# A change to a kernel

A Trainium2 kernel in Tile for eight cores. Each change is traced through the code before it is run; then its result is given, and at the end why.

## The inputs

From the reference program:

~~~python
D_MODEL = 1024
BATCH = 1
SEQ = 1024
DEPTH = 1
MIX_WIDTH = D_MODEL
GMLP_WIDTH = MIX_WIDTH // 2
RWKV_WIDTH = MIX_WIDTH - GMLP_WIDTH
HEAD_DIM = 64
GMLP_HEADS = GMLP_WIDTH // HEAD_DIM
RWKV_HEADS = RWKV_WIDTH // HEAD_DIM
CHUNK = 128
DECAY_LORA = 32
ICLR_LORA = 32
GATE_LORA = 96
RWKV_PROJ = 3 * RWKV_WIDTH + DECAY_LORA + ICLR_LORA + GATE_LORA
IN_WIDTH = 2 * GMLP_WIDTH + RWKV_PROJ
N_GROUPS = 4
EXPERTS_PER_GROUP = 8
N_EXPERTS = N_GROUPS * EXPERTS_PER_GROUP
TOP_K = 2
EXPERT_HIDDEN = 512
MOE_BLOCK = 128
RMS_EPS = 1e-6
LN_EPS = 1e-5
GN_EPS = 64e-5
kernel_name = "hybrid_gmlp_rwkv7_hmoe_block"
~~~

The reference program's inputs, by name, type and shape, before any split over the cores:

~~~text
x: bfloat16 [1, 1024, 1024]
c: bfloat16 [1, 1024]
ada_w: bfloat16 [1, 1024, 6144]
ada_b: bfloat16 [1, 6144]
norm1_g: bfloat16 [1, 1024]
w_in: bfloat16 [1, 1024, 2720]
gmlp_ln_w: bfloat16 [1, 512]
gmlp_ln_b: bfloat16 [1, 512]
gmlp_ws: bfloat16 [1, 8, 128, 128]
gmlp_bs: bfloat16 [1, 8, 128]
rwkv_mu: bfloat16 [1, 1696]
rwkv_w0: bfloat16 [1, 512]
rwkv_w2: bfloat16 [1, 32, 512]
rwkv_a0: bfloat16 [1, 512]
rwkv_a2: bfloat16 [1, 32, 512]
rwkv_g2: bfloat16 [1, 96, 512]
rwkv_k_k: bfloat16 [1, 512]
rwkv_k_a: bfloat16 [1, 512]
rwkv_r_k: bfloat16 [1, 8, 64]
rwkv_gn_w: bfloat16 [1, 512]
rwkv_gn_b: bfloat16 [1, 512]
w_out: bfloat16 [1, 1024, 1024]
norm2_g: bfloat16 [1, 1024]
router_group_w: bfloat16 [1, 1024, 4]
router_group_b: bfloat16 [1, 4]
router_expert_w: bfloat16 [1, 1024, 32]
router_expert_b: bfloat16 [1, 32]
moe_w_gate: bfloat16 [1, 32, 1024, 512]
moe_w_up: bfloat16 [1, 32, 1024, 512]
moe_w_down: bfloat16 [1, 32, 512, 1024]
final_norm_g: bfloat16 [1024]
~~~

## The kernel

This version passes the check below. Parts that the changes do not touch are left out, as marked.

~~~python
import numpy as np
import ml_dtypes
import concourse.bass as bass
from concourse import mybir
from concourse.kernels.custom_comms.mesh import tile_mesh_allgather_device, tile_mesh_alltoall_device
BF, FH, F32, I32 = mybir.dt.bfloat16, mybir.dt.float16, mybir.dt.float32, mybir.dt.int32
U32 = mybir.dt.uint32
AF = mybir.ActivationFunctionType
OP = mybir.AluOpType
AX = mybir.AxisListType
RG = [list(range(8))]
EM05 = float(np.exp(-0.5))
CC = 38.8
YS = 2.0 ** -6
def input_shard_spec():
    col = (None, None, ("core_a", "core_b", "hbm"))
    return {"ada_w": col, "ada_b": (None, ("core_a", "core_b", "hbm"))}
def _consts():
    i = np.arange(128)
    I = np.eye(128)
    incl = (i[:, None] <= i[None, :]) * 1.0
    strict = (i[:, None] < i[None, :]) * 1.0
    lower = strict.T
    blk = (i[:, None] // 64 == i[None, :] // 64) * 1.0
    iota = np.broadcast_to(i[None, :], (128, 128))
    tok = i[:, None] + 128 * np.arange(8)[None, :]
    sel = np.zeros((128, 4, 128))
    hs = np.zeros((128, 4, 8))
# ... lines 29 to 36 left out
    for k, v in parts.items():
        off[k] = (o, v.shape[1])
        cols.append(v)
        o += v.shape[1]
    h = np.concatenate(cols, 1).astype(np.float16)
    b = np.concatenate([I, blk, hs.reshape(128, 32)], 1).astype(ml_dtypes.bfloat16)
    return h, off, b
def kernel(tc, ins, outs):
    nc = tc.nc
    V, S, G, PE, SY = nc.vector, nc.scalar, nc.gpsimd, nc.tensor, nc.sync
    out = outs[0]
    ch_np, off, cb_np = _consts()
    ch_d = nc.inline_tensor(ch_np, name="c_half")
    cb_d = nc.inline_tensor(cb_np, name="c_bf")
    bm_d = nc.inline_tensor(np.array([[0.0]] + [[1.0]] * 7, dtype=np.float32), name="c_bm")
    from contextlib import ExitStack
    with ExitStack() as es:
        cp = es.enter_context(tc.tile_pool(name="cp", bufs=1))
        wp = es.enter_context(tc.tile_pool(name="wp", bufs=1))
        dp = es.enter_context(tc.tile_pool(name="dp", bufs=1, space=bass.MemoryType.DRAM))
        ps1 = es.enter_context(tc.tile_pool(name="ps1", bufs=4, space=bass.MemoryType.PSUM))
        ps2 = es.enter_context(tc.tile_pool(name="ps2", bufs=2, space=bass.MemoryType.PSUM))
        def one(shape, dt=F32, name="one"):
            return ps1.tile(shape, dt, name=name, tag="one")
        def big(shape, dt=F32, name="big"):
            return ps2.tile(shape, dt, name=name, tag="big")
        def st(shape, dt, name, tag=None, bufs=None):
            kw = {}
            if tag:
                kw["tag"] = tag
            if bufs:
                kw["bufs"] = bufs
            return sp.tile(shape, dt, name=name, **kw)
        p1 = ExitStack()
        sp = p1.enter_context(tc.tile_pool(name="sp", bufs=1))
        pid_sp = SY.partition_id()
        pid_v = V.partition_id()
        adaw = wp.tile([128, 8, 768], BF, name="adaw", tag="hbuf", bufs=2)
        for hh in range(2):
            SY.dma_start(adaw[:, 4 * hh:4 * hh + 4, :], ins["ada_w"][0, 512 * hh:512 * hh + 512, :].rearrange("(kt p) f -> p kt f", p=128))
        xrow = cp.tile([128, 1024], BF, name="xrow")
        SY.dma_start(xrow[:], ins["x"][0, bass.ds(pid_sp * 128, 128), :])
        xb = st([1, 1024], BF, "xb", tag="xb")
        bidx = SY.snap((pid_sp * 128 + 1023) % 1024)
        SY.dma_start(xb[:], ins["x"][0, bass.ds(bidx, 1), :])
        bm = st([1, 1], F32, "bm")
        SY.dma_start(bm[:], bm_d[bass.ds(pid_sp, 1), :])
        CH = cp.tile([128, ch_np.shape[1]], FH, name="CH")
        S.dma_start(CH[:], ch_d[:, :])
        CB = cp.tile([128, 288], BF, name="CB")
        S.dma_start(CB[:], cb_d[:, :])
        def C(n):
            o, w = off[n]
            return CH[:, o:o + w]
        mh = cp.tile([128, 128], F32, name="mh")
        G.memset(mh[:], -0.5)
        selF = cp.tile([8, 512], F32, name="selF")
        V.tensor_copy(selF[:], C("sel")[0:8, :])
        def head_rsqrt(sqt, scale, eps, op, nm):
            hp = one([8, 128], F32, "hp")
            for i in range(4):
                PE.matmul(hp[:], CB[:, 256 + 8 * i:264 + 8 * i], sqt[:, i * 128:i * 128 + 128], start=i == 0, stop=i == 3)
            hs_ = st([8, 128], F32, "hs" + nm, tag="hs")
            V.tensor_scalar(hs_[:], hp[:], scale, eps, OP.mult, op)
            G.tensor_tensor(hs_[:], hs_[:], mh[0:8, :], OP.pow)
            bp_ = one([128, 512], F32, "hbp")
            for i in range(4):
                PE.matmul(bp_[:, i * 128:i * 128 + 128], selF[:, i * 128:i * 128 + 128], hs_[:], start=True, stop=True)
            return bp_
        identh, identb, blkb = C("I"), CB[:, 0:128], CB[:, 128:256]
        rows = cp.tile([128, 128], BF, name="rows")
        G.memset(rows[:], 0.0)
        ro, nrow = {}, 0
        for nm, ap, n in [("c", ins["c"][0], 8), ("adab", ins["ada_b"][0], 6), ("n1", ins["norm1_g"][0], 8),
                          ("n2", ins["norm2_g"][0], 8), ("mu", ins["rwkv_mu"][0], 12), ("w0", ins["rwkv_w0"][0], 4),
                          ("a0", ins["rwkv_a0"][0], 4), ("kk", ins["rwkv_k_k"][0], 4), ("ka", ins["rwkv_k_a"][0], 4),
                          ("rk", ins["rwkv_r_k"][0].rearrange("h d -> (h d)"), 4), ("gw", ins["rwkv_gn_w"][0], 4),
                          ("gb", ins["rwkv_gn_b"][0], 4)]:
            S.dma_start(rows[nrow:nrow + n, :], ap[0:n * 128].rearrange("(n p) -> n p", p=128))
            ro[nm] = nrow
            nrow += n
        S.dma_start(rows[nrow:nrow + 1, 0:64], ins["rwkv_mu"][0][1536:1600].rearrange("(n p) -> n p", n=1))
        ro["muw"] = nrow
        nrow += 1
        S.dma_start(rows[nrow:nrow + 1, 0:96], ins["rwkv_mu"][0][1600:1696].rearrange("(n p) -> n p", n=1))
        ro["mug"] = nrow
        nrow += 1
        tp = one([128, 128], BF, "tp")
        PE.transpose(tp[:], rows[:], identb)
        colv = cp.tile([128, 128], F32, name="colv")
        V.tensor_copy(colv[:], tp[:])
        cT = cp.tile([128, 8], BF, name="cT")
        V.tensor_copy(cT[:], tp[:, 0:8])
        def cv(n, k=1):
            return colv[:, ro[n]:ro[n] + k]
        win = wp.tile([128, 8, 2720], BF, name="win", tag="win")
        wsrc = ins["w_in"][0].rearrange("(kt p) f -> p kt f", p=128)
        for lo, hi in [(2560, 2720), (1536, 2048), (1024, 1536), (2048, 2560), (512, 1024), (0, 512)]:
            SY.dma_start(win[:, :, lo:hi], wsrc[:, :, lo:hi])
        lw2 = cp.tile([64, 512], BF, name="lw2")
        S.dma_start(lw2[0:32, :], ins["rwkv_w2"][0])
        S.dma_start(lw2[32:64, :], ins["rwkv_a2"][0])
        lg2 = cp.tile([96, 512], BF, name="lg2")
        S.dma_start(lg2[:], ins["rwkv_g2"][0])
        wst = st([128, 8, 128], BF, "wst")
        S.dma_start(wst[:], ins["gmlp_ws"][0].rearrange("h t s -> t h s"))
        bsr = cp.tile([8, 128], BF, name="bsr")
        S.dma_start(bsr[:], ins["gmlp_bs"][0])
        lnwb = st([128, 2, 512], BF, "lnwb", tag="xb")
        S.dma_start(lnwb[:, 0, :], ins["gmlp_ln_w"][0].partition_broadcast(128))
        S.dma_start(lnwb[:, 1, :], ins["gmlp_ln_b"][0].partition_broadcast(128))
        rw = cp.tile([128, 8, 36], BF, name="rw")
        S.dma_start(rw[:, :, 0:4], ins["router_group_w"][0].rearrange("(kt p) f -> p kt f", p=128))
        S.dma_start(rw[:, :, 4:36], ins["router_expert_w"][0].rearrange("(kt p) f -> p kt f", p=128))
        rb = cp.tile([128, 36], BF, name="rb")
        S.dma_start(rb[:, 0:4], ins["router_group_b"][0].partition_broadcast(128))
        S.dma_start(rb[:, 4:36], ins["router_expert_b"][0].partition_broadcast(128))
        fng = cp.tile([128, 1024], BF, name="fng")
        S.dma_start(fng[:], ins["final_norm_g"][:].partition_broadcast(128))
        wout = wp.tile([128, 8, 1024], BF, name="wout", tag="hbuf", bufs=2)
        SY.dma_start(wout[:], ins["w_out"][0].rearrange("(kt p) f -> p kt f", p=128))
        scr = st([128, 1024], BF, "scr")
        ss = st([128, 2], F32, "ss")
        S.activation(scr[:], xrow[:], AF.Square, accum_out=ss[:, 0:1])
        scr1 = st([1, 1024], BF, "scr1", tag="scr")
        ssb = st([1, 2], F32, "ssb")
        S.activation(scr1[:], xb[:], AF.Square, accum_out=ssb[:, 0:1])
        def rstd_of(dst, src, scale, eps):
            V.tensor_scalar(dst, src, scale, eps, OP.mult, OP.add)
            G.tensor_tensor(dst, dst, mh[0:dst.shape[0], 0:1], OP.pow)
        rs = st([128, 1], F32, "rs")
        rstd_of(rs[:], ss[:, 0:1], 1.0 / 1024, 1e-6)
# ... lines 169 to 172 left out
        xn = st([128, 1024], FH, "xn", tag="xn")
        V.tensor_scalar(xn[:], xrow[:], rs[:, 0:1], None, OP.mult)
        xtp = one([128, 8, 128], FH, "xtp")
        for kt in range(8):
            PE.transpose(xtp[:, kt, :], xn[:, kt * 128:kt * 128 + 128], identh)
        xtb = one([128, 8], F32, "xtb")
        for kt in range(8):
            PE.matmul(xtb[:, kt:kt + 1], xb[0:1, kt * 128:kt * 128 + 128], rsbh[:], start=True, stop=True)
        mps = one([128, 6], F32, "mps")
        for j in range(6):
            for kt in range(8):
                PE.matmul(mps[:, j:j + 1], adaw[:, kt, j * 128:j * 128 + 128], cT[:, kt:kt + 1], start=kt == 0, stop=kt == 7)
        mown = st([128, 6], F32, "mown")
        V.tensor_add(mown[:], mps[:], cv("adab", 6))
        mod = cp.tile([128, 8, 6], F32, name="mod")
        tile_mesh_allgather_device(tc, mod[:], mown[:], "R p f -> S p R f", replica_groups=RG)
        modf = mod[:].rearrange("p r f -> p (r f)")
        sh1, sc1, ga1, sh2, sc2, ga2 = [modf[:, 8 * i:8 * i + 8] for i in range(6)]
        A1 = st([128, 8], F32, "A1")
        V.scalar_tensor_tensor(A1[:], sc1, 1.0, cv("n1", 8), OP.add, OP.mult)
        hT = st([128, 8, 129], FH, "hT")
        hb0 = st([128, 8], F32, "hb0")
        V.tensor_mul(hb0[:], xtb[:], A1[:])
        sh1m = st([128, 8], F32, "sh1m")
        bmb = one([128, 1], F32, "bmb")
        onesf = st([1, 128], F32, "onesf")
        G.memset(onesf[:], 1.0)
        PE.matmul(bmb[:], onesf[:], bm[:], start=True, stop=True)
        bms = st([128, 1], F32, "bms")
        V.tensor_copy(bms[:], bmb[:])
        V.tensor_scalar(sh1m[:], sh1, bms[:, 0:1], None, OP.mult)
        V.tensor_add(hT[:, :, 0], hb0[:], sh1m[:])
        for kt in range(8):
            if kt % 2 == 0:
                V.tensor_scalar(hT[:, kt, 1:129], xtp[:, kt, :], A1[:, kt:kt + 1], sh1[:, kt:kt + 1], OP.mult, OP.add)
            else:
                S.activation(hT[:, kt, 1:129], xtp[:, kt, :], AF.Identity, bias=sh1[:, kt:kt + 1], scale=A1[:, kt:kt + 1])
        modh = st([128, 4, 8], FH, "modh")
        V.tensor_copy(modh[:, 0, :], ga1)
        V.scalar_tensor_tensor(modh[:, 1, :], sc2, 1.0, cv("n2", 8), OP.add, OP.mult)
        V.tensor_copy(modh[:, 2, :], sh2)
        V.tensor_copy(modh[:, 3, :], ga2)
        mum = st([128, 128], F32, "mum")
        V.tensor_scalar(mum[:], colv[:], -1.0, 1.0, OP.mult, OP.add)
        def zmix(dst, zp, mucol, n=128):
            t = st([128, 128], F32, "zt", tag="zt", bufs=3)
            S.activation(t[0:n, :], zp[0:n, 0:128], AF.Copy, scale=colv[0:n, mucol:mucol + 1])
            V.scalar_tensor_tensor(dst, zp[0:n, 1:129], mum[0:n, mucol:mucol + 1], t[0:n, :], OP.mult, OP.add)
        zl = big([128, 2, 256], F32, "zl")
        for i, (lo, w) in enumerate([(2560, 64), (2624, 96)]):
            for kt in range(8):
                PE.matmul(zl[0:w, i, 0:129], win[:, kt, lo:lo + w], hT[:, kt, :], start=kt == 0, stop=kt == 7)
        lor = st([128, 2, 128], F32, "lor")
        zmix(lor[0:64, 0, :], zl[:, 0, :], ro["muw"], 64)
        zmix(lor[0:96, 1, :], zl[:, 1, :], ro["mug"], 96)
        lorh = st([128, 2, 128], FH, "lorh")
        S.activation(lorh[0:32, 0, :], lor[0:32, 0, :], AF.Tanh)
        V.tensor_copy(lorh[32:64, 0, :], lor[32:64, 0, :])
        S.activation(lor[0:96, 1, :], lor[0:96, 1, :], AF.Tanh, scale=0.5)
        V.tensor_scalar(lorh[0:96, 1, :], lor[0:96, 1, :], 0.5, 0.5, OP.mult, OP.add)
        zs = {}
        for nm, base, mc in [("k", 1536, 4), ("r", 1024, 0), ("v", 2048, 8)]:
            zp = big([128, 4, 256], F32, "zp")
            for i in range(4):
                for kt in range(8):
                    PE.matmul(zp[:, i, 0:129], win[:, kt, base + i * 128:base + i * 128 + 128], hT[:, kt, :], start=kt == 0, stop=kt == 7)
            z = st([128, 4, 128], FH, "z" + nm)
            for i in range(4):
                zmix(z[:, i, :], zp[:, i, :], ro["mu"] + mc + i)
            zs[nm] = z
        zk, zr, zv_ = zs["k"], zs["r"], zs["v"]
        def fl(t):
            return t[:].rearrange("p a b -> p (a b)")
        half0 = st([128, 8], F32, "half0")
        V.tensor_scalar(half0[:], colv[:, ro["w0"]:ro["w0"] + 8], 0.5, None, OP.mult)
        wl = one([128, 4, 128], F32, "wl")
        for i in range(4):
            PE.matmul(wl[:, i, :], lw2[0:32, i * 128:i * 128 + 128], lorh[0:32, 0, :], start=True, stop=True)
        al = one([128, 4, 128], F32, "al")
        for i in range(4):
            PE.matmul(al[:, i, :], lw2[32:64, i * 128:i * 128 + 128], lorh[32:64, 0, :], start=True, stop=True)
        gl = one([128, 4, 128], F32, "gl")
        for i in range(4):
            PE.matmul(gl[:, i, :], lg2[:, i * 128:i * 128 + 128], lorh[0:96, 1, :], start=True, stop=True)
        sg = st([128, 4, 128], F32, "sg", tag="A")
        at = st([128, 4, 128], F32, "at")
        for i in range(4):
            S.activation(sg[:, i, :], wl[:, i, :], AF.Tanh, bias=half0[:, i:i + 1], scale=0.5)
            S.activation(at[:, i, :], al[:, i, :], AF.Tanh, bias=half0[:, 4 + i:5 + i], scale=0.5)
        V.tensor_scalar(fl(sg), fl(sg), 0.5, 0.5, OP.mult, OP.add)
        V.tensor_scalar(fl(at), fl(at), 0.5, 0.5, OP.mult, OP.add)
        gT = st([128, 4, 128], FH, "gT")
        S.copy(gT[:], gl[:])
        cs = st([128, 4, 129], F32, "cs", tag="F")
        V.memset(cs[:, :, 0:1], 0.0)
        for i in range(4):
            V.tensor_tensor_scan(cs[:, i, 1:129], C("ones"), sg[:, i, :], 0.0, OP.mult, OP.add)
        ccp = st([128, 2], F32, "ccp")
        G.memset(ccp[:, 0:1], CC)
        G.memset(ccp[:, 1:2], -CC)
        E0 = st([128, 4, 129], F32, "E0", tag="E")
        E1 = st([128, 4, 129], F32, "E1")
        E2 = st([128, 4, 128], F32, "E2", tag="D")
        S.activation(fl(E0), fl(cs), AF.Exp, scale=-EM05)
        S.activation(fl(E1), fl(cs), AF.Exp, scale=-EM05, bias=ccp[:, 0:1])
        S.activation(E2[:], cs[:, :, 1:129], AF.Exp, scale=EM05, bias=ccp[:, 1:2])
        eT1 = st([128, 4], F32, "eT1")
        V.tensor_copy(eT1[:], E1[:, :, 128])
        eT = st([128, 4], F32, "eT")
        V.tensor_copy(eT[:], E0[:, :, 128])
        def bc(nm):
            return cv(nm, 4).unsqueeze(2).to_broadcast([128, 4, 128])
        kkr = st([128, 4, 128], F32, "kkr", tag="B")
        V.tensor_mul(kkr[:], zk[:], bc("kk"))
        sq = st([128, 4, 128], BF, "sq")
        S.activation(sq[:], kkr[:], AF.Square)
        rn = head_rsqrt(fl(sq), 1.0, 1e-24, OP.max, "k")
        kk = st([128, 4, 128], F32, "kk")
        V.tensor_mul(fl(kk), fl(kkr), rn[:])
        km = st([128, 4, 128], F32, "km")
        for i in range(4):
            V.tensor_scalar(km[:, i, :], at[:, i, :], cv("ka", 4)[:, i:i + 1], mum[:, ro["ka"] + i:ro["ka"] + i + 1], OP.mult, OP.add)
        V.tensor_mul(km[:], km[:], zk[:])
        nb = st([128, 4, 128], F32, "nb", tag="F")
        V.scalar_tensor_tensor(fl(nb), fl(kk), -1.0, fl(at), OP.mult, OP.mult)
        AR = st([128, 4, 2, 128], BF, "AR")
        V.tensor_mul(AR[:, :, 0, :], kk[:], E1[:, :, 0:128])
        V.tensor_mul(AR[:, :, 1, :], zr[:], E1[:, :, 1:129])
        BT = st([128, 4, 128], BF, "BT")
        KT = st([128, 4, 128], BF, "KT")
        bE = st([128, 4, 128], F32, "bE", tag="A")
        V.tensor_mul(bE[:], nb[:], E2[:])
        kE = st([128, 4, 128], F32, "kE", tag="B")
        V.tensor_mul(kE[:], km[:], E2[:])
        S.copy(BT[:], bE[:])
        S.copy(KT[:], kE[:])
        At = st([128, 4, 128], FH, "At")
        Rt = st([128, 4, 128], FH, "Rt")
        G.tensor_mul(At[:], kk[:], E0[:, :, 0:128])
        G.tensor_mul(Rt[:], zr[:], E0[:, :, 1:129])
        Bs = st([128, 4, 128], FH, "Bs")
        Ks = st([128, 4, 128], FH, "Ks")
        for i in range(4):
            S.activation(Bs[:, i, :], bE[:, i, :], AF.Copy, scale=eT1[:, i:i + 1])
            S.activation(Ks[:, i, :], kE[:, i, :], AF.Copy, scale=eT1[:, i:i + 1])
        rowt = {}
        for nm, src in [("v", zv_), ("b", Bs), ("k", Ks)]:
            tpp = one([128, 512], FH, "tpp")
            for i in range(4):
                PE.transpose(tpp[:, i * 128:i * 128 + 128], src[:, i, :], identh)
            r = st([128, 512], FH, "row" + nm)
            S.copy(r[:], tpp[:])
            rowt[nm] = r
        Vr, Br, Kr = rowt["v"], rowt["b"], rowt["k"]
        rkk = st([128, 4, 128], F32, "rkk", tag="Cc")
        G.tensor_mul(rkk[:], zr[:], km[:])
        rkb = st([128, 4, 128], BF, "rkb")
        for i in range(4):
            G.tensor_scalar(rkb[:, i, :], rkk[:, i, :], cv("rk", 4)[:, i:i + 1], None, OP.mult)
        bps = one([128, 512], F32, "bps")
        PE.matmul(bps[:], blkb, fl(rkb), start=True, stop=True)
        bg = st([128, 4, 128], F32, "bg")
        V.tensor_mul(fl(bg), bps[:], fl(zv_))
        gw = st([128, 4, 128], F32, "gw")
        for i in range(4):
            G.tensor_scalar(gw[:, i, :], gT[:, i, :], cv("gw", 4)[:, i:i + 1], None, OP.mult)
            G.tensor_scalar(bg[:, i, :], bg[:, i, :], cv("gb", 4)[:, i:i + 1], None, OP.add)
        G.tensor_mul(bg[:], bg[:], gT[:])
        mask2 = CH[:, off["strict"][0]:off["strict"][0] + 256].unsqueeze(1).to_broadcast([128, 2, 256])
        mix = wp.tile([128, 8192], FH, name="mix", tag="hbuf", bufs=2)
        gram = mix[:, 0:4096].rearrange("p (h a t) -> p h a t", h=8, a=2)
        PP = st([128, 8, 2, 128], FH, "PP", tag="PP", bufs=2)
        for h in range(8):
            i, b0 = h // 2, 64 * (h % 2)
            sl = slice(b0, b0 + 64)
            gp = big([128, 1024], F32, "gp")
            PE.matmul(gp[:, 0:256], BT[sl, i, :], AR[sl, i].rearrange("p a t -> p (a t)"), start=True, stop=True)
# ... lines 350 to 355 left out
        for g in range(2):
            xp = one([128, 4, 128], F32, "xp")
            for hl in range(4):
                h = 4 * g + hl
                i, b0 = h // 2, 64 * (h % 2)
                kc = slice(0, 64) if h % 2 == 0 else slice(64, 128)
                vc = slice(64, 128) if h % 2 == 0 else slice(0, 64)
                PE.matmul(xp[:, hl, kc], At[:, i, :], CH[:, off["I"][0] + b0:off["I"][0] + b0 + 64], start=hl == 0, stop=True, skip_group_check=True)
                PE.matmul(xp[:, hl, vc], gram[:, h, 1, 0:128], Vr[:, h * 64:h * 64 + 64], start=False, stop=True, skip_group_check=True)
            Xp.append(xp)
        def lT(h, P):
            return gram[:, h, 0, 0:128] if P is None else P[:, h, 1, :]
        Pcur, first = PP, True
        for step in range(7):
            Pn = st([128, 8, 2, 128], FH, "Pn", tag="PP", bufs=2) if step < 6 else None
            for g in range(2):
                xp = Xp[g]
                if (step + g) % 2 == 0:
                    V.tensor_copy(Xs[:, 4 * g:4 * g + 4, :], xp[:])
                else:
                    S.copy(Xs[:, 4 * g:4 * g + 4, :], xp[:])
                if step < 6:
                    pp = big([128, 4, 2, 128], F32, "pp")
                for hl in range(4):
                    h = 4 * g + hl
                    PT = gram[:, h, 0, 0:128] if first else Pcur[:, h, 1, :]
                    PN = Pcur[:, h, 0, :]
# ... lines 383 to 405 left out
        for i in range(4):
            for b0 in (0, 64):
                o = slice(b0, b0 + 64)
                V.scalar_tensor_tensor(mn[o, 0, i, :], CH[o, off["I"][0] + b0:off["I"][0] + b0 + 64], eT[o, i:i + 1], mnp[o, 0, i, :], OP.mult, OP.add)
        S.activation(mn[:, 1], mnp[:, 1], AF.Copy, scale=YS)
        mna = mix[:, 4096:8192].rearrange("p (r f) -> p r f", r=8)
        tile_mesh_allgather_device(tc, mna, mn[:].rearrange("p a i f -> p (a i f)"), "R p f -> S p R f", replica_groups=RG)
        QY = st([128, 8, 128], FH, "QY", tag="PP", bufs=2)
# ... lines 414 to 417 left out
        for g in range(2):
            qp = one([128, 4, 128], F32, "qp")
            for hl in range(4):
                h = 4 * g + hl
# ... lines 422 to 425 left out
                PE.matmul(qp[b0:b0 + 64, hl, :], CH[:, off["I"][0] + b0:off["I"][0] + b0 + 64], Rt[:, i, :], start=False, stop=True, skip_group_check=True)
                S.activation(QY[:, h, :], qp[:, hl, :], AF.Copy, scale=qsc[:, h % 2:h % 2 + 1])
        zup = one([128, 4, 128], F32, "zup")
        for i in range(4):
            for kt in range(8):
                PE.matmul(zup[:, i, :], win[:, kt, i * 128:i * 128 + 128], hT[:, kt, 1:129], start=kt == 0, stop=kt == 7)
        zvp = one([128, 512], F32, "zvp")
        for kt in range(8):
            PE.matmul(zvp[:], hT[:, kt, 1:129], win[:, kt, 512:1024], start=kt == 0, stop=kt == 7)
        def gelu(dst, zp, nm):
            zc = st([128, 512], F32, "zc" + nm, tag="B")
            S.copy(zc[:], zp)
            t = st([128, 512], F32, "gt" + nm, tag="Cc")
            S.activation(t[:], zp, AF.Square)
            V.tensor_scalar(t[:], t[:], 0.044715, 1.0, OP.mult, OP.add)
            V.tensor_mul(t[:], t[:], zc[:])
            S.activation(t[:], t[:], AF.Tanh, scale=float(np.sqrt(2 / np.pi)))
            V.tensor_scalar(t[:], t[:], 0.5, 0.5, OP.mult, OP.add)
            V.tensor_mul(dst, t[:], zc[:])
        uT = st([128, 512], FH, "uT")
        gelu(uT[:], zup[:].rearrange("p a b -> p (a b)"), "u")
        vg = st([128, 512], F32, "vg", tag="A")
        gelu(vg[:], zvp[:], "v")
        bst = st([128, 6], F32, "bst")
        V.bn_stats(bst[:], vg[:])
        mv = st([128, 2], F32, "mv")
        V.bn_aggr(mv[:], bst[:])
        lrs = st([128, 1], F32, "lrs")
        V.tensor_scalar(lrs[:], mv[:, 1:2], 1e-5, None, OP.add)
        G.tensor_tensor(lrs[:], lrs[:], mh[:, 0:1], OP.pow)
        V.tensor_scalar(vg[:], vg[:], mv[:, 0:1], lrs[:, 0:1], OP.subtract, OP.mult)
        vn = st([128, 512], FH, "vn")
        G.tensor_mul(vg[:], vg[:], lnwb[:, 0, :])
        G.tensor_add(vn[:], vg[:], lnwb[:, 1, :])
        wtp = one([128, 8, 128], BF, "wtp")
        for h in range(8):
            PE.transpose(wtp[:, h, :], wst[:, h, :], identb)
        wT = st([128, 8, 128], BF, "wT", tag="xn")
        V.tensor_mul(wT[:], wtp[:], C("incl").unsqueeze(1).to_broadcast([128, 8, 128]))
        mxp = one([128, 4, 128], F32, "mxp")
        yT = st([128, 8, 128], FH, "yT")
        for i in range(4):
            PE.matmul(mxp[:, i, :], CH[0:8, off["sel"][0] + 128 * i:off["sel"][0] + 128 * i + 128], bsr[:], start=True, stop=False, skip_group_check=True)
            for h in (2 * i, 2 * i + 1):
                b0 = 64 * (h % 2)
                PE.matmul(mxp[b0:b0 + 64, i, :], vn[:, h * 64:h * 64 + 64], wT[:, h, :], start=False, stop=True, skip_group_check=True)
        V.tensor_mul(yT[:, 0:4, :].rearrange("p a b -> p (a b)"), mxp[:].rearrange("p a b -> p (a b)"), uT[:])
        wg, wu, wd = {}, {}, {}
        blk23 = wp.tile([128, 2720 * 8], BF, name="blk23", tag="win")
        def load_expert(j):
            e = bass.ds(pid_sp + 8 * j, 1)
            def slot(k, nm, shp):
                idx = {(2, 1): 0, (2, 2): 1, (3, 0): 2, (3, 1): 3, (3, 2): 4}.get((j, k))
                if idx is not None:
                    return blk23[:, idx * 4096:idx * 4096 + 4096].rearrange("p (a b) -> p a b", a=shp[0])
                if j == 1:
                    return st([128] + shp, BF, nm + str(j))[:]
                return wp.tile([128] + shp, BF, name=nm + str(j))[:]
            for k, (dct, nm, src, shp) in enumerate([(wg, "wg", "moe_w_gate", [8, 512]), (wu, "wu", "moe_w_up", [8, 512]), (wd, "wd", "moe_w_down", [4, 1024])]):
                dct[j] = slot(k, nm, shp)
                SY.dma_start(dct[j], ins[src][0, e].rearrange("o (kt p) f -> p (o kt) f", p=128))
        for j in (0, 2, 3):
            load_expert(j)
        bct = []
        for q in range(4):
            bp = big([128, 1024], F32, "bp")
            for kt in range(8):
                PE.matmul(bp[:, kt * 128:kt * 128 + 128], modh[:, q, kt:kt + 1].to_broadcast([128, 128]), identh, start=True, stop=True)
            t = cp.tile([128, 1024], FH, name=f"bct{q}")
            S.copy(t[:], bp[:])
            bct.append(t)
        g1b, a2b, s2b, g2b = bct
        Sh = st([128, 8, 256], FH, "Sh", tag="PP", bufs=2)
        V.memset(Sh[:, 0, :], 0.0)
        V.tensor_copy(Sh[:, 1, :], mna[:, 0, 256:512])
        for c in range(1, 7):
            sp_ = one([128, 4, 64], F32, "sp_")
            for h in range(8):
                i, b0 = h // 2, 64 * (h % 2)
# ... lines 505 to 507 left out
        SI = st([128, 8, 64], FH, "SI")
        G.tensor_copy(SI[64:128, 0:8:2, :], CH[64:128, off["I"][0] + 64:off["I"][0] + 128].unsqueeze(1).to_broadcast([64, 4, 64]))
        G.tensor_copy(SI[0:64, 1:8:2, :], CH[0:64, off["I"][0]:off["I"][0] + 64].unsqueeze(1).to_broadcast([64, 4, 64]))
        for b0 in (0, 64):
            o = slice(b0, b0 + 64)
            V.tensor_copy(SI[o, b0 // 64:8:2, :], Sh[o, bass.ds(pid_v, 1), :].rearrange("p o (i f) -> p (o i) f", i=4))
        yp = one([128, 4, 128], F32, "yp")
        for h in range(8):
            i, b0 = h // 2, 64 * (h % 2)
            PE.matmul(yp[b0:b0 + 64, i, :], SI[:, h, :], QY[:, h, :], start=True, stop=True)
        ysb = st([128, 512], FH, "ysb")
        V.tensor_copy(ysb[:], yp[:].rearrange("p a b -> p (a b)"))
        mp = one([128, 512], F32, "mp")
        PE.matmul(mp[:], C("blkm"), ysb[:], start=True, stop=True)
        yc = st([128, 512], F32, "yc", tag="D")
        V.tensor_sub(yc[:], ysb[:], mp[:])
        ysq = st([128, 512], BF, "ysq")
        S.activation(ysq[:], yc[:], AF.Square)
        yr = head_rsqrt(ysq[:], 1.0 / 64, 64e-5 * YS * YS, OP.add, "y")
        V.tensor_mul(yc[:], yc[:], fl(gw))
        V.tensor_mul(yc[:], yc[:], yr[:])
        V.tensor_add(yT[:, 4:8, :].rearrange("p a b -> p (a b)"), yc[:], fl(bg))
        op_ = big([128, 1024], F32, "op_")
        for n in range(2):
            for kt in range(8):
                PE.matmul(op_[:, n * 512:n * 512 + 512], yT[:, kt, :], wout[:, kt, n * 512:n * 512 + 512], start=kt == 0, stop=kt == 7)
        x1 = cp.tile([128, 1024], F32, name="x1")
        V.tensor_mul(x1[:], op_[:], g1b[:])
        V.tensor_add(x1[:], x1[:], xrow[:])
        p1.close()
        sp = es.enter_context(tc.tile_pool(name="sp2", bufs=1, reuse_waits="tile"))
# ... lines 539 to 548 left out
        H = wp.tile([128, 8, 1024], FH, name="H", tag="hbuf", bufs=2)
        tile_mesh_allgather_device(tc, H[:], h2h[:], "R p f -> S p R f", replica_groups=RG)
        htp = one([128, 8, 128], FH, "htp")
        for kt in range(8):
            PE.transpose(htp[:, kt, :], h2h[:, kt * 128:kt * 128 + 128], identh)
        h2T = st([128, 8, 128], FH, "h2T")
        V.tensor_copy(h2T[:], htp[:])
        lp = one([128, 36], F32, "lp")
        for kt in range(8):
            PE.matmul(lp[:], h2T[:, kt, :], rw[:, kt, :], start=kt == 0, stop=kt == 7)
        lg = st([128, 36], F32, "lg")
        V.tensor_add(lg[:], lp[:], rb[:])
        gm = st([128, 8], F32, "gm")
        V.tensor_reduce(gm[:, 0:1], lg[:, 0:4], AX.X, OP.max)
        V.tensor_scalar(gm[:, 1:2], gm[:, 0:1], -1.0, None, OP.mult)
        gex = st([128, 4], F32, "gex")
        S.activation(gex[:], lg[:, 0:4], AF.Exp, bias=gm[:, 1:2], accum_out=gm[:, 2:3])
        goh = st([128, 4], F32, "goh")
        V.tensor_scalar(goh[:], lg[:, 0:4], gm[:, 0:1], None, OP.is_ge)
        V.tensor_scalar(goh[:], goh[:], 1.0, 1e30, OP.subtract, OP.mult)
        el = st([128, 4, 8], F32, "el")
# ... lines 570 to 605 left out
        ybuf = dp.tile([1024, 1024], BF, name="ybuf")
        zt0 = cp.tile([128, 512], BF, name="zt0")
        G.memset(zt0[:], 0.0)
        S.dma_start(ybuf[:, :].rearrange("(p r) (a f) -> p (r a) f", r=8, f=512), zt0[:].unsqueeze(1).to_broadcast([128, 16, 512]))
        def block(j):
# ... lines 611 to 623 left out
            XT = st([128, 8, 128], FH, "XT", tag="XT", bufs=2)
# ... lines 625 to 669 left out
        R = wp.tile([128, 8, 1024], BF, name="R", tag="hbuf", bufs=2)
# ... lines 671 to 684 left out
        FO = wp.tile([128, 8, 1024], BF, name="FO", tag="hbuf", bufs=2)
# ... lines 686 to 688 left out
~~~

## The check

Each version is built for the chip and then run in the instruction-level simulator with its race detector on. The run must end, and the outputs must be finite and agree with the reference within bounds. A version can fail by a data race, a semaphore race, a deadlock, NaN or inf, wrong values, a read of memory that it has not written, or a refusal by the build. The simulator fills memory that was never written with NaN and refuses most reads of bytes that still belong to an earlier tile. Tile gives a tile its slot at its first write; tiles of one tag take their slots in the order in which the code first writes them, while other ready work may be reordered; a deadlock over slots is found when the kernel is built.

## Change 1, to the kernel above

~~~diff
--- before.py
+++ after.py
@@ -56,6 +56,8 @@
         dp = es.enter_context(tc.tile_pool(name="dp", bufs=1, space=bass.MemoryType.DRAM))
         ps1 = es.enter_context(tc.tile_pool(name="ps1", bufs=4, space=bass.MemoryType.PSUM))
         ps2 = es.enter_context(tc.tile_pool(name="ps2", bufs=2, space=bass.MemoryType.PSUM))
+        def dep(a, b):
+            tc.add_manual_dep(a.ins, b.ins.name, mybir.DependencyInfo(mybir.DependencyClass.Sync, mybir.DependencyReason.DATA), reason="pace")
         def one(shape, dt=F32, name="one"):
             return ps1.tile(shape, dt, name=name, tag="one")
         def big(shape, dt=F32, name="big"):
@@ -71,6 +73,10 @@
         sp = p1.enter_context(tc.tile_pool(name="sp", bufs=1))
         pid_sp = SY.partition_id()
         pid_v = V.partition_id()
+        c8 = cp.tile([8, 128], BF, name="c8")
+        S.dma_start(c8[:], ins["c"][0].rearrange("(n p) -> n p", p=128))
+        CB = cp.tile([128, 288], BF, name="CB")
+        S.dma_start(CB[:], cb_d[:, :])
         adaw = wp.tile([128, 8, 768], BF, name="adaw", tag="hbuf", bufs=2)
         for hh in range(2):
             SY.dma_start(adaw[:, 4 * hh:4 * hh + 4, :], ins["ada_w"][0, 512 * hh:512 * hh + 512, :].rearrange("(kt p) f -> p kt f", p=128))
@@ -83,78 +89,84 @@
         SY.dma_start(bm[:], bm_d[bass.ds(pid_sp, 1), :])
         CH = cp.tile([128, ch_np.shape[1]], FH, name="CH")
         S.dma_start(CH[:], ch_d[:, :])
-        CB = cp.tile([128, 288], BF, name="CB")
-        S.dma_start(CB[:], cb_d[:, :])
         def C(n):
             o, w = off[n]
             return CH[:, o:o + w]
-        mh = cp.tile([128, 128], F32, name="mh")
+        mh = cp.tile([128, 1], F32, name="mh")
         G.memset(mh[:], -0.5)
         selF = cp.tile([8, 512], F32, name="selF")
         V.tensor_copy(selF[:], C("sel")[0:8, :])
+        def newton(x, shp, nm):
+            xi = st(shp, I32, "nxi" + nm, tag="nxi")
+            V.tensor_scalar(xi[:], x[:].bitcast(I32), 1, None, OP.logical_shift_right)
+            V.tensor_scalar(xi[:], xi[:], -1.0, float(0x5F3759DF), OP.mult, OP.add)
+            y = st(shp, F32, "ny" + nm, tag="ny")
+            cur = xi[:].bitcast(F32)
+            a = st(shp, F32, "na" + nm, tag="na")
+            for it in range(3):
+                V.tensor_mul(a[:], cur, cur)
+                V.scalar_tensor_tensor(a[:], a[:], -0.5, x[:], OP.mult, OP.mult)
+                V.scalar_tensor_tensor(y[:], a[:], 1.5, cur, OP.add, OP.mult)
+                cur = y[:]
+            return y
         def head_rsqrt(sqt, scale, eps, op, nm):
             hp = one([8, 128], F32, "hp")
             for i in range(4):
                 PE.matmul(hp[:], CB[:, 256 + 8 * i:264 + 8 * i], sqt[:, i * 128:i * 128 + 128], start=i == 0, stop=i == 3)
             hs_ = st([8, 128], F32, "hs" + nm, tag="hs")
             V.tensor_scalar(hs_[:], hp[:], scale, eps, OP.mult, op)
-            G.tensor_tensor(hs_[:], hs_[:], mh[0:8, :], OP.pow)
+            hs_ = newton(hs_, [8, 128], nm)
             bp_ = one([128, 512], F32, "hbp")
             for i in range(4):
                 PE.matmul(bp_[:, i * 128:i * 128 + 128], selF[:, i * 128:i * 128 + 128], hs_[:], start=True, stop=True)
             return bp_
         identh, identb, blkb = C("I"), CB[:, 0:128], CB[:, 128:256]
+        ctp = one([128, 8], BF, "ctp")
+        PE.transpose(ctp[:], c8[:], identb[0:8, 0:8])
+        cT = cp.tile([128, 8], BF, name="cT")
+        V.tensor_copy(cT[:], ctp[:])
         rows = cp.tile([128, 128], BF, name="rows")
-        G.memset(rows[:], 0.0)
+        V.memset(rows[:], 0.0)
         ro, nrow = {}, 0
-        for nm, ap, n in [("c", ins["c"][0], 8), ("adab", ins["ada_b"][0], 6), ("n1", ins["norm1_g"][0], 8),
-                          ("n2", ins["norm2_g"][0], 8), ("mu", ins["rwkv_mu"][0], 12), ("w0", ins["rwkv_w0"][0], 4),
+        for nm, ap, n in [("adab", ins["ada_b"][0], 6), ("n1", ins["norm1_g"][0], 8), ("mu", ins["rwkv_mu"][0], 12),
+                          ("muw", None, 1), ("mug", None, 1), ("w0", ins["rwkv_w0"][0], 4),
                           ("a0", ins["rwkv_a0"][0], 4), ("kk", ins["rwkv_k_k"][0], 4), ("ka", ins["rwkv_k_a"][0], 4),
                           ("rk", ins["rwkv_r_k"][0].rearrange("h d -> (h d)"), 4), ("gw", ins["rwkv_gn_w"][0], 4),
-                          ("gb", ins["rwkv_gn_b"][0], 4)]:
-            S.dma_start(rows[nrow:nrow + n, :], ap[0:n * 128].rearrange("(n p) -> n p", p=128))
+                          ("gb", ins["rwkv_gn_b"][0], 4), ("n2", ins["norm2_g"][0], 8)]:
+            eng = S if nm in ("adab", "n1", "mu") else G
+            if nm == "muw":
+                G.dma_start(rows[nrow:nrow + 1, 0:64], ins["rwkv_mu"][0][1536:1600].rearrange("(n p) -> n p", n=1))
+            elif nm == "mug":
+                G.dma_start(rows[nrow:nrow + 1, 0:96], ins["rwkv_mu"][0][1600:1696].rearrange("(n p) -> n p", n=1))
+            else:
+                eng.dma_start(rows[nrow:nrow + n, :], ap[0:n * 128].rearrange("(n p) -> n p", p=128))
             ro[nm] = nrow
             nrow += n
-        S.dma_start(rows[nrow:nrow + 1, 0:64], ins["rwkv_mu"][0][1536:1600].rearrange("(n p) -> n p", n=1))
-        ro["muw"] = nrow
-        nrow += 1
-        S.dma_start(rows[nrow:nrow + 1, 0:96], ins["rwkv_mu"][0][1600:1696].rearrange("(n p) -> n p", n=1))
-        ro["mug"] = nrow
-        nrow += 1
         tp = one([128, 128], BF, "tp")
         PE.transpose(tp[:], rows[:], identb)
         colv = cp.tile([128, 128], F32, name="colv")
         V.tensor_copy(colv[:], tp[:])
-        cT = cp.tile([128, 8], BF, name="cT")
-        V.tensor_copy(cT[:], tp[:, 0:8])
         def cv(n, k=1):
             return colv[:, ro[n]:ro[n] + k]
         win = wp.tile([128, 8, 2720], BF, name="win", tag="win")
         wsrc = ins["w_in"][0].rearrange("(kt p) f -> p kt f", p=128)
-        for lo, hi in [(2560, 2720), (1536, 2048), (1024, 1536), (2048, 2560), (512, 1024), (0, 512)]:
-            SY.dma_start(win[:, :, lo:hi], wsrc[:, :, lo:hi])
+        dchain = []
+        def paced(dst, src, after=None):
+            d = SY.dma_start(dst, src)
+            if len(dchain) >= 2:
+                dep(d, dchain[-2])
+            if after is not None:
+                dep(d, after)
+            dchain.append(d)
+        def load_win(lo, hi, after=None):
+            paced(win[:, :, lo:hi], wsrc[:, :, lo:hi], after)
+        load_win(2560, 2720)
+        load_win(1536, 2048)
         lw2 = cp.tile([64, 512], BF, name="lw2")
-        S.dma_start(lw2[0:32, :], ins["rwkv_w2"][0])
-        S.dma_start(lw2[32:64, :], ins["rwkv_a2"][0])
+        G.dma_start(lw2[0:32, :], ins["rwkv_w2"][0])
+        G.dma_start(lw2[32:64, :], ins["rwkv_a2"][0])
         lg2 = cp.tile([96, 512], BF, name="lg2")
-        S.dma_start(lg2[:], ins["rwkv_g2"][0])
-        wst = st([128, 8, 128], BF, "wst")
-        S.dma_start(wst[:], ins["gmlp_ws"][0].rearrange("h t s -> t h s"))
-        bsr = cp.tile([8, 128], BF, name="bsr")
-        S.dma_start(bsr[:], ins["gmlp_bs"][0])
-        lnwb = st([128, 2, 512], BF, "lnwb", tag="xb")
-        S.dma_start(lnwb[:, 0, :], ins["gmlp_ln_w"][0].partition_broadcast(128))
-        S.dma_start(lnwb[:, 1, :], ins["gmlp_ln_b"][0].partition_broadcast(128))
-        rw = cp.tile([128, 8, 36], BF, name="rw")
-        S.dma_start(rw[:, :, 0:4], ins["router_group_w"][0].rearrange("(kt p) f -> p kt f", p=128))
-        S.dma_start(rw[:, :, 4:36], ins["router_expert_w"][0].rearrange("(kt p) f -> p kt f", p=128))
-        rb = cp.tile([128, 36], BF, name="rb")
-        S.dma_start(rb[:, 0:4], ins["router_group_b"][0].partition_broadcast(128))
-        S.dma_start(rb[:, 4:36], ins["router_expert_b"][0].partition_broadcast(128))
-        fng = cp.tile([128, 1024], BF, name="fng")
-        S.dma_start(fng[:], ins["final_norm_g"][:].partition_broadcast(128))
-        wout = wp.tile([128, 8, 1024], BF, name="wout", tag="hbuf", bufs=2)
-        SY.dma_start(wout[:], ins["w_out"][0].rearrange("(kt p) f -> p kt f", p=128))
+        G.dma_start(lg2[:], ins["rwkv_g2"][0])
         scr = st([128, 1024], BF, "scr")
         ss = st([128, 2], F32, "ss")
         S.activation(scr[:], xrow[:], AF.Square, accum_out=ss[:, 0:1])
@@ -183,9 +195,32 @@
             for kt in range(8):
                 PE.matmul(mps[:, j:j + 1], adaw[:, kt, j * 128:j * 128 + 128], cT[:, kt:kt + 1], start=kt == 0, stop=kt == 7)
         mown = st([128, 6], F32, "mown")
-        V.tensor_add(mown[:], mps[:], cv("adab", 6))
+        mown_i = V.tensor_add(mown[:], mps[:], cv("adab", 6))
         mod = cp.tile([128, 8, 6], F32, name="mod")
         tile_mesh_allgather_device(tc, mod[:], mown[:], "R p f -> S p R f", replica_groups=RG)
+        load_win(1024, 1536, after=mown_i)
+        load_win(2048, 2560)
+        load_win(512, 1024)
+        load_win(0, 512)
+        wst = st([128, 8, 128], BF, "wst")
+        G.dma_start(wst[:], ins["gmlp_ws"][0].rearrange("h t s -> t h s"))
+        bsr = cp.tile([8, 128], BF, name="bsr")
+        G.dma_start(bsr[:], ins["gmlp_bs"][0])
+        lnwb = st([128, 2, 512], BF, "lnwb", tag="xb")
+        G.dma_start(lnwb[:, 0, :], ins["gmlp_ln_w"][0].partition_broadcast(128))
+        G.dma_start(lnwb[:, 1, :], ins["gmlp_ln_b"][0].partition_broadcast(128))
+        rw = cp.tile([128, 8, 36], BF, name="rw")
+        G.dma_start(rw[:, :, 0:4], ins["router_group_w"][0].rearrange("(kt p) f -> p kt f", p=128))
+        G.dma_start(rw[:, :, 4:36], ins["router_expert_w"][0].rearrange("(kt p) f -> p kt f", p=128))
+        rb = cp.tile([128, 36], BF, name="rb")
+        G.dma_start(rb[:, 0:4], ins["router_group_b"][0].partition_broadcast(128))
+        G.dma_start(rb[:, 4:36], ins["router_expert_b"][0].partition_broadcast(128))
+        fng = cp.tile([128, 1024], BF, name="fng")
+        G.dma_start(fng[:], ins["final_norm_g"][:].partition_broadcast(128))
+        wout = wp.tile([128, 8, 1024], BF, name="wout", tag="hbuf", bufs=2)
+        wosrc = ins["w_out"][0].rearrange("(kt p) f -> p kt f", p=128)
+        for q in range(2):
+            paced(wout[:, 4 * q:4 * q + 4, :], wosrc[:, 4 * q:4 * q + 4, :])
         modf = mod[:].rearrange("p r f -> p (r f)")
         sh1, sc1, ga1, sh2, sc2, ga2 = [modf[:, 8 * i:8 * i + 8] for i in range(6)]
         A1 = st([128, 8], F32, "A1")
@@ -284,7 +319,7 @@
             return cv(nm, 4).unsqueeze(2).to_broadcast([128, 4, 128])
         kkr = st([128, 4, 128], F32, "kkr", tag="B")
         V.tensor_mul(kkr[:], zk[:], bc("kk"))
-        sq = st([128, 4, 128], BF, "sq")
+        sq = st([128, 4, 128], BF, "sq", tag="q16")
         S.activation(sq[:], kkr[:], AF.Square)
         rn = head_rsqrt(fl(sq), 1.0, 1e-24, OP.max, "k")
         kk = st([128, 4, 128], F32, "kk")
@@ -308,7 +343,7 @@
         S.copy(KT[:], kE[:])
         At = st([128, 4, 128], FH, "At")
         Rt = st([128, 4, 128], FH, "Rt")
-        G.tensor_mul(At[:], kk[:], E0[:, :, 0:128])
+        V.tensor_mul(At[:], kk[:], E0[:, :, 0:128])
         G.tensor_mul(Rt[:], zr[:], E0[:, :, 1:129])
         Bs = st([128, 4, 128], FH, "Bs")
         Ks = st([128, 4, 128], FH, "Ks")
@@ -326,18 +361,17 @@
         Vr, Br, Kr = rowt["v"], rowt["b"], rowt["k"]
         rkk = st([128, 4, 128], F32, "rkk", tag="Cc")
         G.tensor_mul(rkk[:], zr[:], km[:])
-        rkb = st([128, 4, 128], BF, "rkb")
-        for i in range(4):
-            G.tensor_scalar(rkb[:, i, :], rkk[:, i, :], cv("rk", 4)[:, i:i + 1], None, OP.mult)
+        rkb = st([128, 4, 128], BF, "rkb", tag="q16")
+        for i in range(4):
+            S.activation(rkb[:, i, :], rkk[:, i, :], AF.Copy, scale=cv("rk", 4)[:, i:i + 1])
         bps = one([128, 512], F32, "bps")
         PE.matmul(bps[:], blkb, fl(rkb), start=True, stop=True)
         bg = st([128, 4, 128], F32, "bg")
         V.tensor_mul(fl(bg), bps[:], fl(zv_))
         gw = st([128, 4, 128], F32, "gw")
         for i in range(4):
-            G.tensor_scalar(gw[:, i, :], gT[:, i, :], cv("gw", 4)[:, i:i + 1], None, OP.mult)
-            G.tensor_scalar(bg[:, i, :], bg[:, i, :], cv("gb", 4)[:, i:i + 1], None, OP.add)
-        G.tensor_mul(bg[:], bg[:], gT[:])
+            S.activation(gw[:, i, :], gT[:, i, :], AF.Copy, scale=cv("gw", 4)[:, i:i + 1])
+            V.scalar_tensor_tensor(bg[:, i, :], bg[:, i, :], cv("gb", 4)[:, i:i + 1], gT[:, i, :], OP.add, OP.mult)
         mask2 = CH[:, off["strict"][0]:off["strict"][0] + 256].unsqueeze(1).to_broadcast([128, 2, 256])
         mix = wp.tile([128, 8192], FH, name="mix", tag="hbuf", bufs=2)
         gram = mix[:, 0:4096].rearrange("p (h a t) -> p h a t", h=8, a=2)
@@ -455,8 +489,8 @@
         G.tensor_tensor(lrs[:], lrs[:], mh[:, 0:1], OP.pow)
         V.tensor_scalar(vg[:], vg[:], mv[:, 0:1], lrs[:, 0:1], OP.subtract, OP.mult)
         vn = st([128, 512], FH, "vn")
-        G.tensor_mul(vg[:], vg[:], lnwb[:, 0, :])
-        G.tensor_add(vn[:], vg[:], lnwb[:, 1, :])
+        V.tensor_mul(vg[:], vg[:], lnwb[:, 0, :])
+        V.tensor_add(vn[:], vg[:], lnwb[:, 1, :])
         wtp = one([128, 8, 128], BF, "wtp")
         for h in range(8):
             PE.transpose(wtp[:, h, :], wst[:, h, :], identb)
@@ -483,7 +517,7 @@
                 return wp.tile([128] + shp, BF, name=nm + str(j))[:]
             for k, (dct, nm, src, shp) in enumerate([(wg, "wg", "moe_w_gate", [8, 512]), (wu, "wu", "moe_w_up", [8, 512]), (wd, "wd", "moe_w_down", [4, 1024])]):
                 dct[j] = slot(k, nm, shp)
-                SY.dma_start(dct[j], ins[src][0, e].rearrange("o (kt p) f -> p (o kt) f", p=128))
+                paced(dct[j], ins[src][0, e].rearrange("o (kt p) f -> p (o kt) f", p=128))
         for j in (0, 2, 3):
             load_expert(j)
         bct = []
@@ -521,7 +555,7 @@
         PE.matmul(mp[:], C("blkm"), ysb[:], start=True, stop=True)
         yc = st([128, 512], F32, "yc", tag="D")
         V.tensor_sub(yc[:], ysb[:], mp[:])
-        ysq = st([128, 512], BF, "ysq")
+        ysq = st([128, 512], BF, "ysq", tag="q16")
         S.activation(ysq[:], yc[:], AF.Square)
         yr = head_rsqrt(ysq[:], 1.0 / 64, 64e-5 * YS * YS, OP.add, "y")
         V.tensor_mul(yc[:], yc[:], fl(gw))
~~~

### Trace

1. Inventory in diff order.
 - `dep` is new: a Sync edge between two instructions.
 - `c8` and `CB` move to the head of the S queue.
 - `mh` shrinks to [128,1].
 - `newton` is new, with tags `nxi`, `ny`, `na`, each [8,128] and 4 bytes per element. It replaces the G `pow` in `head_rsqrt`.
 - `ctp` is a new PSUM tile of tag "one"; `cT` now comes from it.
 - `rows` is reordered without "c", partly loaded from G, and cleared by V.
 - `load_win` and `paced` chain the SY loads of `win`, `wout` and the experts.
 - Small weights move to G, later in the code.
 - `sq`, `rkb`, `ysq` share tag "q16".
 - Elementwise work moves from G to V or S (`At`, `rkb`, `gw`, `bg`, `vg`, `vn`).

2. Are all uses of `mh` still in range? The printed ones are `mh[0:dst.shape[0], 0:1]` in `rstd_of` and `mh[:, 0:1]` for `lrs`. The one wide use, `mh[0:8, :]`, is removed. Lines 169 to 172 and 539 to 548 are left out; no printed line shows a wider use.

3. Does the path of c give the same values? `c8` is [8,128], row n holding c[128n..128n+127]. `PE.transpose(ctp[:], c8[:], identb[0:8, 0:8])` contracts over 8 partitions and writes [128,8] in bf16, the input dtype. Column n is chunk n, as `tp[:, 0:8]` was. Eight 2-byte elements at unit step make four whole words, which satisfies the transpose write rule that the Trainium skill gives on its PSUM page. `CB` is loaded before `identb` is used, and Tile sees that write.

4. Do the row indices still hold? New order: adab 0–5, n1 6–13, mu 14–25, muw 26, mug 27, w0 28–31, a0 32–35, kk 36–39, ka 40–43, rk 44–47, gw 48–51, gb 52–55, n2 56–63. The read `colv[:, ro["w0"]:ro["w0"] + 8]` needs a0 right after w0: 28–35, correct. `ro["mu"] + mc + i` reaches 14+8+3=25, correct. `mum` takes the same indices. The short rows 26 and 27 have their tails zeroed by `V.memset(rows[:], 0.0)`, and the DMAs overlap that write, so Tile orders them. No printed line asks for `cv("c")`.

5. Is `newton` right numerically? Before the loop: the bit pattern is shifted right by 1, an exact bit operation. Then `-1.0 * xi + 0x5F3759DF` runs in fp32. For x = 1.0 the pattern 0x3F800000 shifts to 532676608 and the result is about 1064786400. Rounding at this size costs at most some 128 units, a relative 1e-5 in the guess. The result stays positive and inside int32.
 Each trip forms a = cur², a = -0.5·a·x, y = (a + 1.5)·cur, which is Newton's step for x^(-1/2). An initial error near 3.4% becomes about 1.7e-3, then 5e-6, then fp32 rounding.
 Trips 2 and 3 write `y` in place over `cur`, element by element at the same address, so no shifted overlap occurs.

6. Could x be zero or negative there? For "k", `OP.max` with 1e-24 keeps x ≥ 1e-24; y is near 1e12 and cur² near 1e24, both within fp32. For "y" the added term is 64e-5·2^-12, about 1.6e-7, on a non-negative mean square. Neither produces inf.

7. Are the operands of `newton` legal? Shift, multiply and add are V `tensor_scalar` operations on SBUF; both scalars are immediates. `bitcast` keeps 4-byte elements. V read-after-write between successive steps is ordered by Tile, which emits the semaphores from tile accesses; the bitcast views name the same tiles. `hs_` is rebound to the returned tile, and `hs_[:]` feeds the broadcast matmul as fp32, the dtype used before.

8. Do PSUM slots of tag "one" still rotate? First writes: `ctp`, `tp`, `xtp`, `xtb` fill four slots. `mps` waits for a release; `cT` is copied from `ctp` with no later prerequisite. `bmb` needs another; `tp` is released by the `colv` copy. `wl` takes one freed by `xtp` or an earlier finished tile, and those readers (`hT`) do not depend on `wl`. No wait points forward.

9. Can the pacing make a cycle? `dep(d, dchain[-2])` gives from=d, to=earlier, matching the edge convention in which a later instruction points to the one it follows. Trip 1 (2560–2720) and trip 2 have no edge. Trip 3 (1024–1536) waits for load 1 and `mown_i`. A middle trip, the first half of `wout`, waits for load 5 (512–1024). `mown_i` needs `adaw`, `cT` and `colv`, none of which needs `win` or `wout`. Expert loads into `blk23` wait until `win` is released, by `zup`, `zvp` and earlier matmuls; those need the six win loads, which precede them in the chain. Every edge goes backward in code order. The call that loads expert 1 is not printed; as a later call it would also look backward.

10. Does `wout` move past another "hbuf" tile? Its first write now follows the first allgather but still precedes `mix`. The order stays `adaw`, `wout`, `mix`, `H`, `R`, `FO`. `mix` takes the slot of `adaw`, whose readers are the `mps` matmuls. Nothing crosses.

11. Is `lnwb` in tag "xb" safe? It waits for readers of `xb`: the square and the `xtb` matmuls, both earlier in code. If G stalls on this DMA, does something `xtb` needs sit behind it? The `rsbh` lines are left out, but they precede it in code, and so do the G-issued rows. Moved loads `wst`, `bsr`, `rw`, `rb`, `fng` are all written before their printed reads.

12. Does "q16" deadlock or corrupt? Order `sq`, `rkb`, `ysq`, one slot. `sq` is last read by the `hp` matmuls, before `rkb` in the code; `rkb` is last read by the `bps` matmul, before `ysq`. Sizes are all 1024 bytes per partition. The shared slot saves 2048 bytes, `newton` adds 1536, `c8` 256, and `mh` saves 508, so space does not grow.

13. Are the moved elementwise operations legal and equal? `gw` and `rkb` use Copy with a per-partition scale, the form `zmix` uses. `bg` becomes (bg + gb)·gT in one V instruction, the same algebra as the removed pair. V reads of `lnwb`, `kk`, `E0` are SBUF operands at partition 0, so the two inputs share a quadrant. G DMAs copy without a cast or transpose, which suits SWDGE; the transfers hold about 1024 runs at most.

14. Weighing: no fault follows from the printed lines. The riskiest new access is the int32 view in `newton`, closed by `V.tensor_scalar(xi[:], x[:].bitcast(I32), 1, ...)` acting on a tile just written by V, followed by three corrective steps. Next is the paced chain, closed by its strictly backward edges. The forecast is a pass, with residual doubt about how the builder treats the integer scalar and the manual Sync edges.

Verdict before the run: it passes the check (chance of passing: 82 in 100).

### Result

The version passed the check.

## Why change 1 passed

A near version was refused by the build:

~~~text
ValueError: Not enough space for pool "sp" with 75.78125 kb per partition, max_allocated=0 in MemoryType.SB. There was 74.53125 kb per partition left
Pool allocated at kernel.py:73
~~~

From that version to this one:

~~~diff
--- before.py
+++ after.py
@@ -320,5 +320,5 @@
         kkr = st([128, 4, 128], F32, "kkr", tag="B")
         V.tensor_mul(kkr[:], zk[:], bc("kk"))
-        sq = st([128, 4, 128], BF, "sq")
+        sq = st([128, 4, 128], BF, "sq", tag="q16")
         S.activation(sq[:], kkr[:], AF.Square)
         rn = head_rsqrt(fl(sq), 1.0, 1e-24, OP.max, "k")
@@ -362,5 +362,5 @@
         rkk = st([128, 4, 128], F32, "rkk", tag="Cc")
         G.tensor_mul(rkk[:], zr[:], km[:])
-        rkb = st([128, 4, 128], BF, "rkb")
+        rkb = st([128, 4, 128], BF, "rkb", tag="q16")
         for i in range(4):
             S.activation(rkb[:, i, :], rkk[:, i, :], AF.Copy, scale=cv("rk", 4)[:, i:i + 1])
@@ -556,5 +556,5 @@
         yc = st([128, 512], F32, "yc", tag="D")
         V.tensor_sub(yc[:], ysb[:], mp[:])
-        ysq = st([128, 512], BF, "ysq")
+        ysq = st([128, 512], BF, "ysq", tag="q16")
         S.activation(ysq[:], yc[:], AF.Square)
         yr = head_rsqrt(ysq[:], 1.0 / 64, 64e-5 * YS * YS, OP.add, "y")
~~~

The tightest place is SBUF space. `newton` in `head_rsqrt` adds three tags to pool "sp", `nxi`, `ny` and `na`. Each is [8,128] at 4 bytes, 512 bytes per partition, together 1536.

The near version keeps `sq`, `rkb` and `ysq` as three separate tiles of 1024 bytes. The build refused it: "sp" wanted 75.78125 kb where 74.53125 was left, an excess of 1.25 kb. The only differing lines add `tag="q16"` to these three. Tiles of one tag share the `bufs` slots, here one, so two slots vanish, 2048 bytes. By that arithmetic the pool needs 73.78125 kb and 0.75 kb stays free. The limit comes from the message, the tag rule from Tile.

Sharing is safe in order. `sq` is last read by the `hp` matmuls, ahead of `rkb`; `rkb` is last read by `PE.matmul(bps[:], blkb, fl(rkb), start=True, stop=True)`, ahead of `ysq`. No reader of an earlier tile waits for a later one.

The untagged tiles also stand in the first kernel. It lacked `newton`'s 1536 bytes in "sp", so by the same sums it needed 74.28125 kb there and fitted.

On a chip. No chip run of this version is shown, and a pass in the simulator leaves that open.

The trace in hindsight. Step 12 decided it: sharing saves 2048 bytes against 1536 added. It gave this one line, and step 14 ranked the int32 view and the paced chain as riskiest instead.

Step 12 is false at "`mh` saves 508": tiles are padded to 32 bytes per partition, so 512 falls to 32 and the saving is 480. The conclusion survives: 2048 + 480 − 1536 − 256 is 736 bytes less.

Step 9 guessed the direction of the manual edge. Steps 2 and 11 leaned on left-out lines. Step 1 is loose in two harmless places: `c8` is new rather than moved, and `lw2` and `lg2` go to G without moving later in the code.

The pass settles, for the simulator, the integer scalar, the paced chain and the accuracy of `newton`.

To carry over. When a change adds work tiles to a nearly full single-buffered pool, sum the added and the shared tags per partition, with padding; for each newly shared tag, check that the last read of one tile precedes the first write of the next.
